# A change to a kernel

A Trainium2 kernel in raw Bass. Each change is traced through the code before it is run; then its result is given, and at the end why.

## The inputs

From the reference program:

~~~python
D_MODEL = 1024
BATCH = 1
SEQ = 512
DEPTH = 2
HEAD_DIM = 64
NSA_HEADS = 8
NSA_KV_GROUPS = 2
NSA_HPG = NSA_HEADS // NSA_KV_GROUPS
NSA_WIDTH = NSA_HEADS * HEAD_DIM
KV_WIDTH = NSA_KV_GROUPS * HEAD_DIM
CMP_BLOCK = 32
CMP_STRIDE = 16
CMP_HIDDEN = 128
SEL_BLOCK = 64
SEL_TOPK = 16
WINDOW = 512
Q_BLOCK = 128
GM_GROUPS = 8
GM_CHUNK = 128
GM_WIDTH = GM_GROUPS * HEAD_DIM
N_BRANCH = 2
D_FF = 2816
ROPE_THETA = 10000.0
EPS = 1e-6
NEG = -1e30
FORCE = 1e4
IN_SIZES = [NSA_WIDTH, 6 * KV_WIDTH, 3 * NSA_HEADS, 2 * GM_WIDTH, D_MODEL, D_MODEL]
IN_WIDTH = sum(IN_SIZES)
IN_SPLITS = np.cumsum(IN_SIZES)[:-1].tolist()
GRID_W = 64
CTX_LEN = 256
N_MIXERS = 2
N_POOL_GROUPS = 4
POOL_WINDOWS = (2, 4, 8, 16)
POOL_GROUP_DIM = D_MODEL // N_POOL_GROUPS
HEAD_DIM_2 = 128
N_Q_HEADS = D_MODEL // HEAD_DIM_2
N_KV_HEADS = 2
Q_PER_KV = N_Q_HEADS // N_KV_HEADS
QKV_DIM = (N_Q_HEADS + 2 * N_KV_HEADS) * HEAD_DIM_2
D_FF_2 = 4 * D_MODEL
N_MOD = 6
N_POOL_LAYERS = (DEPTH + 1) // 2
def setup_inputs(seed=0):
    out = dict(first_inputs(seed))
    for name, value in second_inputs(seed + 1).items():
        if name != "x":
            out[name + "_2"] = value
    return out
def setup_inputs(seed=0):
    import zlib
    import numpy as np
    out = dict(_drawn_inputs(seed))
    spreads = {}
    factors = {'cmp_pe': 7.724,
     'gm_ln_g': 4.613,
     'gm_ln_b': 4.607,
     'gm_bs': 3.21,
     'b_ada_2': 2.676,
     'g_mix_pre_2': 3.464,
     'g_mix_post_2': 2.702,
     'g_mlp_post_2': 2.881,
     'g_q_2': 8.0,
     'g_k_2': 8.0}
    for name, (base, spread) in spreads.items():
        noise = np.random.default_rng([zlib.crc32(name.encode()), seed]).standard_normal(out[name].shape)
        drawn = base * np.exp(spread * noise) if base else spread * noise
        out[name] = __import__('jax').numpy.asarray(drawn.astype(out[name].dtype))
    for name, factor in factors.items():
        out[name] = (out[name] * factor).astype(out[name].dtype)
    return out
~~~

## The kernel

This version passes the check below. Parts that the changes do not touch are left out, as marked.

~~~python
from contextlib import ExitStack
import numpy as np
import concourse.bass as bass
from concourse import mybir
F32 = mybir.dt.float32
F32R = mybir.dt.float32r
BF16 = mybir.dt.bfloat16
ALU = mybir.AluOpType
ACT = mybir.ActivationFunctionType
AX = mybir.AxisListType.X
D = 1024
KT = 8
S = 512
C = 256
NF = 22
NF2 = 32
EPS = 1e-6
ENGINES = ("pe", "act", "dve", "pool", "sp")
def ffn_chunks(nf):
    out, at = [], 0
    while at < nf:
        out.append((at, min(4, nf - at)))
        at += 4
    return out
def plan():
    out = []
    def cols(a, idx, r0, nk, c0, n, w):
        for c in range(c0, c0 + n, w):
            out.append((a, idx, r0, nk, c, min(w, c0 + n - c)))
    def ffn1(l, j):
        cs = ffn_chunks(NF)
        for i, (f0, nf) in enumerate(cs):
            for p in range(0, nf, 2):
                out.append(("ffn_w_in", (l, j), 0, KT, (f0 + p) * 128, 256))
                out.append(("ffn_w_in", (l, j), 0, KT, (NF + f0 + p) * 128, 256))
            for g0, ng in ([cs[i - 1]] if i else []) + ([(f0, nf)] if i == len(cs) - 1 else []):
                cols("ffn_w_out", (l, j), g0 * 128, ng, 0, D, 2048 // ng)
    def ffn2(l):
        cs = ffn_chunks(NF2)
        for i, (f0, nf) in enumerate(cs):
            cols("w_mlp_in_2", (l,), 0, KT, f0 * 128, nf * 128, 256)
            for g0, ng in ([cs[i - 1]] if i else []) + ([(f0, nf)] if i == len(cs) - 1 else []):
                cols("w_mlp_out_2", (l,), g0 * 128, ng, 0, D, 2048 // ng)
    for l in range(2):
# ... lines 45 to 67 left out
def ada_plan():
    out = [(1, l, m, True, False) for l in range(2) for m in range(9)]
    out += [(2, 0, m, True, True) for m in range(6)]
    out += [(2, 1, m, True, m < 2) for m in range(6)]
    return out
VEC = {}
def vec_layout():
    at, out = 0, {}
    for name, n in (("norm_g", 48), ("ada_b", 144), ("final_g", 8), ("b_ada_2", 96), ("g_mix_pre_2", 16),
                    ("g_mix_post_2", 16), ("g_mlp_pre_2", 16), ("g_mlp_post_2", 16), ("pool_scale_2", 8),
                    ("g_q_2", 1), ("g_k_2", 1), ("c", 8), ("c_2", 8), ("c_ctx_2", 8)):
        out[name] = at
        at += n
    return out, at
class Program:
    def __init__(self, nc, ctx):
        self.nc, self.ctx = nc, ctx
        self.queue = {e: [] for e in ENGINES}
        self.count = {e: 0 for e in ENGINES}
        self.sem = {e: ctx.enter_context(nc.semaphore("s_" + e)) for e in ENGINES}
        self.seen = {e: {} for e in ENGINES}
        self.dma_sems = {}
        self.n = 0
    def wait(self, e, *tokens):
        for t in tokens:
            if t is None:
                continue
            if isinstance(t, list):
                self.wait(e, *t)
                continue
            key, sem, val = t
            if self.seen[e].get(key, 0) < val:
                self.seen[e][key] = val
                self.queue[e].append(lambda g, sem=sem, val=val: g.wait_ge(sem, val))
    def op(self, e, fn, *tokens):
        self.wait(e, *tokens)
        self.count[e] += 1
        self.queue[e].append(lambda g, fn=fn, s=self.sem[e]: fn(g).then_inc(s, 1))
        return (e, self.sem[e], self.count[e])
    def quiet(self, e, fn, *tokens):
        self.wait(e, *tokens)
        self.queue[e].append(fn)
    def last(self, e):
        return (e, self.sem[e], self.count[e]) if self.count[e] else None
    def dma(self, e, name, out, in_, *tokens):
        self.wait(e, *tokens)
        if name not in self.dma_sems:
            self.dma_sems[name] = [self.ctx.enter_context(self.nc.semaphore("d_" + name)), 0]
        d = self.dma_sems[name]
        d[1] += 16
        self.queue[e].append(lambda g, s=d[0]: g.dma_start(out, in_).then_inc(s, 16))
        return ("d_" + name, d[0], d[1])
    def everyone(self):
        return [self.last(e) for e in ("pe", "act", "dve", "pool")]
    def barrier(self):
        now = self.everyone()
        for e in ENGINES:
            self.wait(e, now)
    def emit(self, block):
        def run(e):
            def body(g):
                for f in self.queue[e]:
                    f(g)
            return body
        block.tensor(run("pe"))
        block.scalar(run("act"))
        block.vector(run("dve"))
        block.gpsimd(run("pool"))
        block.sync(run("sp"))
def build(nc, A, out):
    ctx = ExitStack()
    P = Program(nc, ctx)
    slots = plan()
    adas = ada_plan()
    VEC, NV = vec_layout()
    names = [0]
    def sb(scope, name, shape, dt=F32):
        names[0] += 1
        return scope.enter_context(nc.sbuf_tensor(f"{name}_{names[0]}", shape, dt))
    with ctx:
        h = sb(ctx, "h", [128, KT, S])
        nH = sb(ctx, "nH", [128, KT, S], F32R)
        nL = sb(ctx, "nL", [128, KT, S], F32R)
        NR, NW, NA = 2, 4, 2
        raw = [sb(ctx, f"raw{i}", [128, 2048]) for i in range(NR)]
        WH = [sb(ctx, f"WH{i}", [128, 2048], F32R) for i in range(NW)]
        WL = [sb(ctx, f"WL{i}", [128, 2048], F32R) for i in range(NW)]
        araw = [sb(ctx, f"araw{i}", [128, 1024]) for i in range(NA)]
        aacc = [sb(ctx, f"aacc{i}", [128, 1024]) for i in range(2)]
        vec = sb(ctx, "vec", [128, NV])
        cs = sb(ctx, "cs", [128, 24])
        mods = sb(ctx, "mods", [128, 38 * 8])
        der = sb(ctx, "der", [128, 2, 32])
        ident = sb(ctx, "ident", [128, 128])
        ones = sb(ctx, "ones", [128, 128])
        epsc = sb(ctx, "epsc", [128, 1])
        tiny = sb(ctx, "tiny", [128, 64])
        banks = [ctx.enter_context(nc.psum_tensor(f"ps{i}", [128, 512], F32)) for i in range(8)]
        class Banks(dict):
            def __init__(self):
                super().__init__({b: None for b in range(8)})
                self.order = list(range(6))
            def __setitem__(self, b, token):
                super().__setitem__(b, token)
                if b < 6:
                    if b in self.order:
                        self.order.remove(b)
                    self.order.append(b)
        bank_free = Banks()
        def take():
            b = bank_free.order.pop(0)
            return b, bank_free[b]
        def mm(out_, lhsT, rhs, start, stop, *tokens, inc=False, **kw):
            f = lambda g: g.matmul(out_, lhsT, rhs, start=start, stop=stop, **kw)
            if inc:
                return P.op("pe", f, *tokens)
            P.quiet("pe", f, *tokens)
        def tr(out_, in_, idn, *tokens, inc=False):
            f = lambda g: g.transpose(out_, in_, idn)
            if inc:
                return P.op("pe", f, *tokens)
            P.quiet("pe", f, *tokens)
        def act(out_, in_, func, *tokens, **kw):
            return P.op("act", lambda g: g.activation(out_, in_, func, **kw), *tokens)
        def tt(out_, a, b, op, *tokens, e="dve"):
            return P.op(e, lambda g: g.tensor_tensor(out_, a, b, op), *tokens)
        def ts(out_, a, s1, s2, op0, op1, *tokens, e="dve"):
            if s2 is None:
                return P.op(e, lambda g: g.tensor_scalar(out_, a, s1, None, op0), *tokens)
            return P.op(e, lambda g: g.tensor_scalar(out_, a, s1, s2, op0, op1), *tokens)
        def stt(out_, a, s, b, op0, op1, *tokens):
            return P.op("dve", lambda g: g.scalar_tensor_tensor(out=out_, in0=a, scalar=s, in1=b, op0=op0, op1=op1),
                        *tokens)
        def cp(e, out_, in_, *tokens):
            if e == "act":
                return act(out_, in_, ACT.Copy, *tokens)
            return P.op(e, lambda g: g.tensor_copy(out_, in_), *tokens)
        t_vec = P.dma("sp", "vec", vec[:, :], A["vec"])
        t_id = P.dma("sp", "ident", ident[:, :], A["ident"])
        t_h = P.dma("sp", "h", h[:, :, :], A["xT"])
        t_ones = P.op("dve", lambda g: g.memset(ones[:, :], 1.0))
        t_eps = P.op("dve", lambda g: g.memset(epsc[:, :], EPS))
        t_cs = act(cs[:, :], vec[:, VEC["c"]:VEC["c"] + 24], ACT.Silu, t_vec)
        for e in ("pe", "act", "dve", "pool"):
            P.wait(e, t_vec, t_id, t_ones, t_eps, t_cs)
        def V(name, i=0, n=8):
            return vec[:, VEC[name] + i:VEC[name] + i + n]
        offs, at = [], 0
        for s in slots:
            offs.append(at)
            at += 128 * s[3] * s[5]
        W = A["wst"]
        st = dict(loaded=0, split=0, used=0)
        t_raw = [None] * len(slots)
        t_hi = [None] * len(slots)
        t_lo = [None] * len(slots)
        t_use = [None] * len(slots)
        def load(k):
            n = slots[k][3] * slots[k][5]
            src = W[offs[k]:offs[k] + 128 * n].rearrange("(p n) -> p n", p=128)
            free = [t_hi[k - NR], t_lo[k - NR]] if k >= NR else None
            t_raw[k] = P.dma("sp", f"raw{k % NR}", raw[k % NR][:, 0:n], src, free)
        def split(k):
            n = slots[k][3] * slots[k][5]
            free = t_use[k - NW] if k >= NW else None
            r, a, b = raw[k % NR], WH[k % NW], WL[k % NW]
            t_hi[k] = act(a[:, 0:n], r[:, 0:n], ACT.Copy, t_raw[k], free)
            t_lo[k] = tt(b[:, 0:n], r[:, 0:n], a[:, 0:n].bitcast(F32), ALU.subtract, t_raw[k], free, t_hi[k])
        def advance():
            done_ = next((i for i in range(st["used"] + 1) if i == st["used"] or t_use[i] is None))
            while st["split"] < min(done_ + NW, len(slots)):
                while st["loaded"] < min(st["split"] + NR, len(slots)):
                    if st["loaded"] >= NR and t_lo[st["loaded"] - NR] is None:
                        break
                    load(st["loaded"])
                    st["loaded"] += 1
                split(st["split"])
                st["split"] += 1
            while st["loaded"] < min(st["split"] + NR, len(slots)):
                load(st["loaded"])
                st["loaded"] += 1
        def slot(want):
            k = st["used"]
            assert slots[k][0] == want, (slots[k], want)
            advance()
            st["used"] += 1
            ada_step()
            _, _, _, nk, _, nc_ = slots[k]
            hi = WH[k % NW][:, 0:nk * nc_].rearrange("p (k c) -> p k c", k=nk)
            lo = WL[k % NW][:, 0:nk * nc_].rearrange("p (k c) -> p k c", k=nk)
            return k, hi, lo, [t_hi[k], t_lo[k]]
        def done(k, tok):
            t_use[k] = tok
        mod_col, c_ = {}, 0
        for b_, l_, m_, a1, a2 in adas:
            mod_col[(b_, l_, m_, 0)] = c_
            c_ += 8
            if a2:
                mod_col[(b_, l_, m_, 1)] = c_
                c_ += 8
        assert c_ <= 38 * 8
        ad = dict(step=0, loaded=0, pend=[])
        t_araw, t_aread, t_acc = {}, {}, [None, None]
        t_red = [None, None]
        acc_i = [0]
        t_mod = {}
        cur = {}
        def ada_load(j):
            t_araw[j] = P.dma("sp", f"araw{j % NA}", araw[j % NA][:, :], A["ast"][j], t_aread.get(j - NA))
        def ada_flush():
            for b, psb, t_pe, m, bias in ad["pend"]:
                t = tt(mods[:, m:m + 8], banks[b][:, 0:8], bias, ALU.add, t_pe)
                bank_free[b] = t
                t_mod[m] = t
            ad["pend"] = []
        def ada_step():
            j = ad["step"]
            if j >= 8 * len(adas):
                ada_flush()
                return
            while ad["loaded"] < min(8 * len(adas), j + NA):
                ada_load(ad["loaded"])
                ad["loaded"] += 1
            b_, l_, m_, a1, a2 = adas[j // 8]
            kt = j % 8
            if kt == 1:
                ada_flush()
            w = araw[j % NA]
            kinds = [0, 1] if a2 else [0]
            for q in kinds:
                if kt == 0:
                    cur[q] = acc_i[0]
                    acc_i[0] = (acc_i[0] + 1) % 2
                a = cur[q]
                col = (0 if b_ == 1 else 8 + 8 * q) + kt
                if kt == 0:
                    t = ts(aacc[a][:, :], w[:, :], cs[:, col:col + 1], None, ALU.mult, None, t_araw[j], t_red[a])
                else:
                    t = stt(aacc[a][:, :], w[:, :], cs[:, col:col + 1], aacc[a][:, :], ALU.mult, ALU.add,
                            t_araw[j], t_acc[a])
                t_acc[a] = t
            t_aread[j] = t
            ad["step"] += 1
            if kt == 7:
                for q in kinds:
                    a = cur[q]
                    b, free = take()
                    for f in range(8):
                        t_pe = mm(banks[b][:, f:f + 1], aacc[a][:, f * 128:f * 128 + 128], ones[:, 0:1], True, True,
                                  free, t_acc[a], inc=(f == 7))
                    t_red[a] = t_pe
                    bias = V("ada_b", l_ * 72 + m_ * 8) if b_ == 1 else V("b_ada_2", l_ * 48 + m_ * 8)
                    ad["pend"].append((b, None, t_pe, mod_col[(b_, l_, m_, q)], bias))
        def mod(b_, l_, m_, q=0):
            m = mod_col[(b_, l_, m_, q)]
            while m not in t_mod:
                if any(p[3] == m for p in ad["pend"]):
                    ada_flush()
                else:
                    ada_step()
            return mods[:, m:m + 8], t_mod[m]
        der_i = [0]
        der_read = [None, None]
        def scaled_gain(g, b_, l_, m_, q=0):
            sh, t1 = mod(b_, l_, m_, q)
            sc, t2 = mod(b_, l_, m_ + 1, q)
            i = der_i[0]
            der_i[0] = 1 - i
            G = der[:, i, 0:8]
            t = stt(G, sc, 1.0, g, ALU.add, ALU.mult, t1, t2, P.last("act"), P.last("dve"), P.last("pool"))
            return G, sh, [t, t1]
        def rstd(scope, tiles, toks, N, dim, pre="n"):
            sq = [sb(scope, f"sq{i}", [128, N]) for i in range(2)]
            ssum = sb(scope, "ssum", [128, N])
            dg = sb(scope, "dg", [128, N])
            t_add = [None] * len(tiles)
            for i, (x, tk) in enumerate(zip(tiles, toks)):
                o = ssum if len(tiles) == 1 else sq[i % 2]
                t = act(o[:, :], x, ACT.Square, tk, t_add[i - 2] if i >= 2 else None)
                if i == 0:
                    t_first = t
                    t_add[0] = t
                elif i == 1:
                    t_add[0] = t_add[1] = tt(ssum[:, :], sq[0][:, :], sq[1][:, :], ALU.add, t_first, t)
                else:
                    t_add[i] = tt(ssum[:, :], ssum[:, :], sq[i % 2][:, :], ALU.add, t, t_add[i - 1])
            t_sum = t_add[-1]
            nt = N // 128
            b, free = take()
            for j in range(nt):
                t = mm(banks[b][:, j:j + 1], ssum[:, j * 128:j * 128 + 128], ones[:, 0:1], True, True,
                       free, t_sum, inc=(j == nt - 1))
            s = sb(scope, "rs", [128, 8])
            t = act(s[:, 0:nt], banks[b][:, 0:nt], ACT.Sqrt, t, bias=epsc[:, 0:1], scale=1.0 / dim)
            bank_free[b] = t
            t = P.op("dve", lambda g: g.reciprocal(s[:, 4:4 + nt], s[:, 0:nt]), t)
            for j in range(nt):
                td = ts(dg[:, j * 128:j * 128 + 128], ident[:, :], s[:, 4 + j:5 + j], None, ALU.mult, None, t)
            b, free = take()
            t = mm(banks[b][:, 0:N], ones[:, :], dg[:, :], True, True, free, td, inc=True)
            return b, t
        def halves(dH, dL, y, tok, free=None):
            t1 = act(dH, y, ACT.Copy, tok, free)
            t2 = tt(dL, y, dH.bitcast(F32), ALU.subtract, tok, t1, free)
            return [t1, t2]
        def normed(tiles, toks, N, G, Sh, t_gs, keep=None):
            outs = []
            with ExitStack() as sc:
                P.barrier()
                b, t_r = rstd(sc, tiles, toks, N, D)
                t_ = [sb(sc, f"t{i}", [128, N]) for i in range(2)]
                y_ = [sb(sc, f"y{i}", [128, N]) for i in range(2)]
                ty = [None] * len(tiles)
                tl = [None] * len(tiles)
                th = [None] * len(tiles)
                for i, x in enumerate(tiles):
                    t, y = t_[i % 2], y_[i % 2]
                    fr = [ty[i - 2], th[i - 2]] if i >= 2 else None
                    t1 = tt(t[:, :], x, banks[b][:, 0:N], ALU.mult, t_r, toks[i], fr)
                    if i == len(tiles) - 1:
                        bank_free[b] = t1
                    sh = Sh[:, i:i + 1] if Sh is not None else None
                    if keep is not None:
                        if sh is None:
                            ty[i] = th[i] = ts(keep(i), t[:, :], G[:, i:i + 1], None, ALU.mult, None, t1, t_gs)
                        else:
                            ty[i] = th[i] = act(keep(i), t[:, :], ACT.Identity, t1, t_gs, scale=G[:, i:i + 1], bias=sh)
                        outs.append(ty[i])
                        continue
                    th[i] = act(nH[:, i, 0:N], t[:, :], ACT.Identity, t1, t_gs, scale=G[:, i:i + 1], bias=sh)
                    ty[i] = ts(y[:, :], t[:, :], G[:, i:i + 1], sh, ALU.mult, ALU.add, t1, t_gs,
                               tl[i - 2] if i >= 2 else None, e="pool")
                    tl[i] = tt(nL[:, i, 0:N], y[:, :], nH[:, i, 0:N].bitcast(F32), ALU.subtract, ty[i], th[i])
                    outs.append([th[i], tl[i]])
            return outs
        def groups(k, hi, lo, tw, xH, xL, tx, N, each=None):
            nk = hi.shape[1]
            res = []
            for c in range(hi.shape[2] // 128):
                b, free = take()
                cc = slice(c * 128, c * 128 + 128)
                for i in range(nk):
                    for n, (w, x) in enumerate(((hi, xH), (hi, xL), (lo, xH))):
                        t = mm(banks[b][:, 0:N], w[:, i, cc], x(i), i == 0 and n == 0, i == nk - 1 and n == 2,
                               free, tw, tx[i], inc=(i == nk - 1 and n == 2))
                res.append((b, t))
                if c == hi.shape[2] // 128 - 1:
                    done(k, t)
                if each:
                    each(c, b, t)
            return res
        def wide(sl, xH, xL, tx, N):
            cols, res = [], []
            for (k, hi, lo, tw) in sl:
                for c in range(hi.shape[2] // 128):
                    b, free = take()
                    cols.append((b, free, k, hi, lo, tw, slice(c * 128, c * 128 + 128)))
            nk = sl[0][1].shape[1]
            toks = {}
            for i in range(nk):
                for b, free, k, hi, lo, tw, cc in cols:
                    for n, (w, x) in enumerate(((hi, xH), (hi, xL), (lo, xH))):
                        t = mm(banks[b][:, 0:N], w[:, i, cc], x(i), i == 0 and n == 0, i == nk - 1 and n == 2,
                               free, tw, tx[i], inc=(i == nk - 1 and n == 2), skip_group_check=True)
                    toks[b] = t
            for b, free, k, *_ in cols:
                res.append((b, toks[b]))
                done(k, toks[b])
            return res
        nHk = lambda N: (lambda i: nH[:, i, 0:N])
        nLk = lambda N: (lambda i: nL[:, i, 0:N])
        def ffn(nf, w_in, w_out, tx, N, gated, sink):
            with ExitStack() as sc:
                P.barrier()
                hH = sb(sc, "hH", [128, 2, 4, N], F32R)
                hL = sb(sc, "hL", [128, 2, 4, N], F32R)
                a_ = [sb(sc, f"a{i}", [128, N]) for i in range(2)]
                y_ = [sb(sc, f"hy{i}", [128, N]) for i in range(2)]
                chunks = ffn_chunks(nf)
                t_hid = {}
                t_out = {}
                rd = [None, None]
                ra = [None, None]
                n_ = [0]
                def hidden(ci):
                    f0, cn = chunks[ci]
                    free_h = t_out.get(ci - 2)
                    for p in range(0, cn, 2):
                        ta, us = {}, {}
                        def first(i, b, t):
                            u = us[i] = n_[0] % 2
                            n_[0] += 1
                            ta[i] = act(a_[u][:, :], banks[b][:, 0:N], ACT.Silu if gated else ACT.Relu, t, ra[u])
                            bank_free[b] = ta[i]
                            if not gated:
                                finish(i, tt(y_[u][:, :], a_[u][:, :], a_[u][:, :], ALU.mult, ta[i], rd[u]))
                        def second(i, b, t):
                            u = us[i]
                            ty = tt(y_[u][:, :], a_[u][:, :], banks[b][:, 0:N], ALU.mult, ta[i], t, rd[u])
                            bank_free[b] = ty
                            finish(i, ty)
                        def finish(i, ty):
                            u = us[i]
                            ra[u] = ty
                            rd[u] = halves(hH[:, ci % 2, p + i, :], hL[:, ci % 2, p + i, :], y_[u][:, :], ty, free_h)
                            t_hid[(ci, p + i)] = rd[u]
                        if ci == 0 and p == 0:
                            res = wide([slot(w_in) for _ in range(2 if gated else 1)], nHk(N), nLk(N), tx, N)
                            for i in range(2):
                                first(i, *res[i])
                            for i in range(2 if gated else 0):
                                second(i, *res[2 + i])
                        else:
                            groups(*slot(w_in), nHk(N), nLk(N), tx, N, first)
                            if gated:
                                groups(*slot(w_in), nHk(N), nLk(N), tx, N, second)
                def outp(ci):
                    f0, cn = chunks[ci]
                    tx_ = [t_hid[(ci, f)] for f in range(cn)]
                    o = 0
                    while o < 8:
                        q = slot(w_out)
                        def each(c, b, t):
                            bank_free[b] = sink(ci == 0, o + c, b, t)
                        res = groups(*q, lambda i: hH[:, ci % 2, i, :], lambda i: hL[:, ci % 2, i, :], tx_, N, each)
                        o += len(res)
                    t_out[ci] = res[-1][1]
                for ci in range(len(chunks)):
                    hidden(ci)
                    if ci:
                        outp(ci - 1)
                outp(len(chunks) - 1)
        th = [t_h] * 8
        htiles = [h[:, i, :] for i in range(8)]
        def add_to_h(gate_of):
            got = []
            def sink(first, o, b, t):
                if not got:
                    got.extend(gate_of())
                gate, t_g = got
                th[o] = stt(h[:, o, :], banks[b][:, :], gate[:, o:o + 1], h[:, o, :], ALU.mult, ALU.add, t, t_g, th[o])
                return th[o]
            return sink
        def ffn_block1(l, j):
            G, Sh, tg = scaled_gain(V("norm_g", (l * 3 + 2 * j) * 8), 1, l, 6 * j)
            tx = normed(htiles, th, S, G, Sh, tg)
            def half_gate():
                g, t_g = mod(1, l, 6 * j + 2)
                gh = der[:, j, 16:24]
                return gh, ts(gh, g, 0.5, None, ALU.mult, None, t_g, P.last("dve"))
            ffn(NF, "ffn_w_in", "ffn_w_out", tx, S, True, add_to_h(half_gate))
        def rope(b, t, N, cosT, sinT, dst, tmp, rot, t_tab, frees):
            for q in range(4):
                d0, s0 = 32 * q, 32 * (q ^ 1)
                tr_ = act(rot[d0:d0 + 32, 0:N], banks[b][s0:s0 + 32, 0:N], ACT.Copy, t, frees)
            t1 = tt(tmp[:, 0:N], banks[b][:, 0:N], cosT, ALU.mult, t, t_tab, frees, tr_)
            bank_free[b] = t1
            t2 = tt(rot[:, 0:N], rot[:, 0:N], sinT, ALU.mult, tr_, t_tab)
            return tt(dst, tmp[:, 0:N], rot[:, 0:N], ALU.add, t1, t2)
# ... lines 527 to 575 left out
                    def each(i, b, t):
                        bank_free[b] = sink(False, o + i, b, t)
                    groups(*q, lambda i: mH[:, i, :], lambda i: mL[:, i, :], t_m, S, each)
            ph.close()
        def attention1(l, tx, yaH, yaL):
# ... lines 581 to 596 left out
            with ExitStack() as sc:
# ... lines 598 to 602 left out
                R = sb(sc, "R", [128, 16, 62])
                RH = sb(sc, "RH", [128, 16, 62], F32R)
                RL = sb(sc, "RL", [128, 16, 62], F32R)
# ... lines 606 to 609 left out
                t_ctab = P.dma("sp", "ctab", ctab[:, :, :], A["crope"])
                t_pe = P.dma("sp", "pe", pe_[:, :, :], A["pe"][l])
                t_w2 = P.dma("sp", "w2", w2[:, :], A["w2"][l])
                t_vt = [None, None]
# ... lines 614 to 618 left out
                for i in range(3):
# ... lines 620 to 634 left out
                    bank_free[b2] = tv
                    bt, free = take()
                    for j in range(4):
                        t_v = tr(banks[bt][:, j * 128:j * 128 + 128], vx[:, j * 128:j * 128 + 128], ident[:, :],
                                 free, tv, inc=(j == 3))
                    t_vt[i - 1] = cp("act", Vt[i - 1][:, :, :], banks[bt][:, :].rearrange("p (a b) -> p a b", a=4), t_v)
                    bank_free[bt] = t_vt[i - 1]
# ... lines 642 to 646 left out
                k, hi, lo, tw = slot("mix_w_in")
                b, free = take()
                for j in range(4):
                    tok_ = slice(j * 128, j * 128 + 128)
                    for i in range(8):
                        for n, (x, w) in enumerate(((nH, hi), (nL, hi), (nH, lo))):
                            t = mm(banks[b][:, j * 32:j * 32 + 24], x[:, i, tok_], w[:, i, 0:24],
                                   i == 0 and n == 0, i == 7 and n == 2, free, tw, tx[i],
                                   inc=(j == 3 and i == 7 and n == 2))
                done(k, t)
                t_gate = act(gate[:, :, :], banks[b][:, 0:128].rearrange("p (a b) -> p a b", a=4)[:, :, 0:24],
# ... lines 658 to 660 left out
                for j in range(2):
# ... lines 662 to 666 left out
                    pb = pe_[:, j, :].unsqueeze(2).broadcast_to([128, 16, 62])
                    tc_ = tt(R[:, :, :], R[:, :, :], pb, ALU.add, tc_, t_pe)
                    r = halves(RH[:, :, :], RL[:, :, :], R[:, :, :], tc_, t_R)
                    k, hi, lo, tw = slot("cmp_w1")
                    b, free = take()
                    for i in range(16):
                        for n, (w, x) in enumerate(((hi, RH), (hi, RL), (lo, RH))):
                            t = mm(banks[b][:, 0:62], w[:, i, :], x[:, i, :], i == 0 and n == 0, i == 15 and n == 2,
                                   free, tw, r, inc=(i == 15 and n == 2))
                    done(k, t)
                    t_R = [t] + r
                    t = act(hc[:, j, :], banks[b][:, 0:62], ACT.Silu, t)
                    bank_free[b] = t
                    if j == 0:
                        b, free = take()
                        t = mm(banks[b][:, 0:62], w2[:, 0:128], hc[:, 0, :], True, True, free, t, t_w2, inc=True)
                        for qd in range(4):
                            d0, s0 = 32 * qd, 32 * (qd ^ 1)
# ... lines 685 to 693 left out
                    else:
                        b, free = take()
                        for g in range(2):
                            t = mm(banks[b][0:31, 64 * g:64 * g + 64], hc[:, 1, 31 * g:31 * g + 31], w2[:, 128:192],
                                   True, True, free, t, t_w2, inc=(g == 1)) or t
                        tz = P.op("dve", lambda g: g.memset(vc[:, :], 0.0))
                        t_vc = cp("dve", vc[0:31, :], banks[b][0:31, 0:128], t, tz)
# ... lines 701 to 703 left out
            PT = [sb(ph, f"PT{i}", [128, S]) for i in range(2)]
# ... lines 705 to 714 left out
            U = len(units)
# ... lines 716 to 723 left out
            def score(u):
                hh, br, qt = units[u]
                hf, g = hh % 2, hh // 4
                ps_ = slice(64 * hf, 64 * hf + 64)
                b, free = take()
                if br == 0:
                    for x in range(4):
                        mm(banks[b][:, 32 * x:32 * x + 32], q[ps_, hh // 2, 128 * x:128 * x + 128], kc[ps_, g, :],
                           x == 0, False, free, wait_c, skip_group_check=True)
                    t = mm(banks[b][:, 0:128], idb[:, :], cneg[:, :], False, True, skip_group_check=True, inc=True)
                    i = ntok["c"] % 2
                    ntok["c"] += 1
# ... lines 736 to 750 left out
                K = (ko if hf == g else ks)[br - 1]
                mm(banks[b][:, 0:nk], q[ps_, hh // 2, 128 * qt:128 * qt + 128], K[ps_, 0:nk], True, False,
                   free, wait_c, skip_group_check=True)
                t = mm(banks[b][:, nk - 128:nk], idb[:, :], negm[:, :], False, True, skip_group_check=True, inc=True)
                i = ntok["i"] % 4
                ntok["i"] += 1
                mx, sm, rr = st_[:, i, 0:1], st_[:, i, 1:2], st_[:, i, 2:3]
                t = P.op("dve", lambda e: e.tensor_reduce(mx, banks[b][:, 0:nk], AX, ALU.max, negate=True),
                         t, p_free.get(i))
                t = act(Pb[i][:, 0:nk], banks[b][:, 0:nk], ACT.Exp, t, bias=mx, accum_out=sm)
                bank_free[b] = t
                t = P.op("dve", lambda e: e.reciprocal(rr, sm), t)
# ... lines 763 to 765 left out
            def turn(u):
                hh, br, qt = units[u]
                t, i = sP[u]
                b, free = take()
                if br == 0:
                    for x in range(4):
                        tp = tr(banks[b][0:32, 128 * x:128 * x + 128], Pc[i][:, x, :], ident[:, :], free, t,
                                inc=(x == 3))
                    pc_free[i] = tp
                    j = ntok["cj"] % 2
# ... lines 776 to 780 left out
                for x in range(qt + 1):
                    tp = tr(banks[b][:, 128 * x:128 * x + 128], Pb[i][:, 128 * x:128 * x + 128], ident[:, :], free, t,
                            inc=(x == qt))
                p_free[i] = tp
                j = ntok["j"] % 2
# ... lines 786 to 790 left out
            def value(u):
# ... lines 792 to 797 left out
                if br == 0:
                    pct_free[j] = mm(banks[ob][ps_, :], vc[:, 64 * g:64 * g + 64], PcT[j][:, :], True, False,
                                     t, o_free[ob], skip_group_check=True, inc=True)
                    return
                for x in range(qt + 1):
                    tp = mm(banks[ob][ps_, 128 * qt:128 * qt + 128], Vt[br - 1][:, x, 64 * g:64 * g + 64],
                            PT[j][:, 128 * x:128 * x + 128], False, last and x == qt, t, skip_group_check=True,
                            inc=(x == qt))
                pt_free[j] = tp
                if last and hf == 1:
# ... lines 808 to 822 left out
        def gmlp(l, tx, ybH, ybL):
            with ExitStack() as sc:
# ... lines 825 to 840 left out
                def each(i, b, t):
                    f = 2 * m + i
                    d = uu[:, f, :] if f < 4 else vf[:, f - 4, :]
                    t = act(d, banks[b][:, :], ACT.Gelu_apprx_tanh, t)
                    bank_free[b] = t
                    if f < 4:
                        t_u[f] = t
                    else:
                        t_v[f - 4] = t
# ... lines 850 to 852 left out
                for tt_ in range(4):
                    b, free = take()
                    for f in range(4):
                        t = tr(banks[b][:, f * 128:f * 128 + 128], vf[:, f, tt_ * 128:tt_ * 128 + 128], ident[:, :],
                               free, t_v[f], inc=(f == 3))
                    s = stt_[:, tt_, :]
                    t0 = t
                    t = P.op("dve", lambda g, s=s, b=b: g.bn_stats(s[:, 0:6], banks[b][:, :]), t)
                    t = P.op("dve", lambda g, s=s: g.bn_aggr(s[:, 6:8], s[:, 0:6]), t)
                    t = act(s[:, 8:9], s[:, 7:8], ACT.Sqrt, t, bias=epsc[:, 0:1])
                    t = P.op("dve", lambda g, s=s: g.reciprocal(s[:, 9:10], s[:, 8:9]), t)
                    t = ts(vn[:, tt_, :], banks[b][:, :], s[:, 6:7], s[:, 9:10], ALU.subtract, ALU.mult, t)
# ... lines 865 to 868 left out
                for f in range(4):
                    b, free = take()
                    for hf in range(2):
                        for tt_ in range(4):
                            g = 2 * f + hf
                            t = mm(banks[b][64 * hf:64 * hf + 64, tt_ * 128:tt_ * 128 + 128],
                                   vn[:, tt_, 64 * g:64 * g + 64], wT[:, g, :], tt_ == 0, tt_ == 3, free, t_w, t_n[tt_],
                                   skip_group_check=True, inc=(hf == 1 and tt_ == 3))
                    v = vf[:, f, :].rearrange("p (a b) -> p a b", a=4)
                    t = tt(v, banks[b][:, :].rearrange("p (a b) -> p a b", a=4),
# ... lines 879 to 919 left out
                def sink(first, o, b, t):
                    if first:
                        tm[o] = cp("dve", ma[:, o, :], banks[b][:, 0:N], t)
                    else:
                        tm[o] = tt(ma[:, o, :], ma[:, o, :], banks[b][:, 0:N], ALU.add, t, tm[o])
                    return tm[o]
# ... lines 926 to 928 left out
        def pool_block(x, tx_, N, q, cnt):
            G, Sh, tg = scaled_gain(V("g_mix_pre_2"), 2, 0, 0, q)
            with ExitStack() as sc:
# ... lines 932 to 944 left out
                for f in range(8):
                    g = f // 2
                    src, t, lo, hi = hp[:, f, :], [tn[f], t_z], 0, N + 16
                    for lev in range(g + 1):
                        a = 1 if lev == 0 else 2 ** (lev - 1)
                        b_ = 0 if lev == 0 else 2 ** (lev - 1)
                        lo, hi = lo + a, hi - b_
                        d = s_[lev % 2]
                        t = tt(d[:, lo:hi], src[:, lo - a:hi - a], src[:, lo + b_:hi + b_], ALU.add, t, prev)
                        src = d
                    o = s_[(g + 1) % 2]
# ... lines 956 to 974 left out
        T = S + C
        G, Sh, tg = scaled_gain(V("g_mix_pre_2", 8), 2, 1, 0, 1)
        with ExitStack() as ph:
# ... lines 978 to 982 left out
            Q = sb(ph, "Q", [128, 8, S])
# ... lines 984 to 994 left out
            def head_norm(b, t, N, dst, gain, roped):
# ... lines 996 to 998 left out
                bank_free[b] = [t0, t1]
                b1, free = take()
                for j in range(nt):
                    t = mm(banks[b1][:, j:j + 1], ssq[:, j * 128:j * 128 + 128], ones[:, 0:1], True, True, free, t1,
                           inc=(j == nt - 1))
                t = act(srs[:, 0:nt], banks[b1][:, 0:nt], ACT.Sqrt, t, bias=epsc[:, 0:1], scale=1.0 / 128)
                bank_free[b1] = t
                t = P.op("dve", lambda g: g.reciprocal(srs[:, 4:4 + nt], srs[:, 0:nt]), t)
                for j in range(nt):
                    td = ts(sdg[:, j * 128:j * 128 + 128], ident[:, :], srs[:, 4 + j:5 + j], None, ALU.mult, None, t)
                b2_, free = take()
                t = mm(banks[b2_][:, 0:N], ones[:, :], sdg[:, 0:N], True, True, free, td, inc=True)
                if not roped:
                    t = tt(dst, qx[:, 0:N], banks[b2_][:, 0:N], ALU.mult, t, t0)
                    bank_free[b2_] = t
# ... lines 1014 to 1026 left out
            def values(b, t, N, hd, base):
                tv = cp("act", vT[:, 0:N], banks[b][:, 0:N], t, fr["vT"])
                bank_free[b] = tv
                bt, free = take()
                for j in range(N // 128):
                    t = tr(banks[bt][:, j * 128:j * 128 + 128], vT[:, j * 128:j * 128 + 128], ident[:, :], free, tv,
                           inc=(j == N // 128 - 1))
                fr["vT"] = t
                t = cp("dve", Vtk[:, base:base + N // 128, hd * 128:hd * 128 + 128],
                       banks[bt][:, 0:N].rearrange("p (a b) -> p a b", b=128), t)
                bank_free[bt] = t
                t_V.append(t)
# ... lines 1039 to 1046 left out
            for m in range(4):
                for i, (b, t) in enumerate(groups(*slot("w_qkv_2"), nHk(S), nLk(S), tx, S)):
                    t_Q[2 * m + i] = head_norm(b, t, S, Q[:, 2 * m + i, :], gq, True)
            for i, (b, t) in enumerate(groups(*slot("w_qkv_2"), nHk(S), nLk(S), tx, S)):
                t_K.append(head_norm(b, t, S, KTt[:, i, C:T], gk, True))
            for i, (b, t) in enumerate(groups(*slot("w_qkv_2"), nHk(S), nLk(S), tx, S)):
                values(b, t, S, i, 2)
# ... lines 1054 to 1056 left out
            PT = sb(ph, "PTb", [128, 2, T])
            yo = sb(ph, "yo2", [128, 2, S])
            st2 = sb(ph, "st2", [128, 4, 8])
            SC = 128 ** -0.5
# ... lines 1061 to 1066 left out
            def score2(u):
# ... lines 1068 to 1072 left out
                for part, (c0, n) in enumerate(((0, 384), (384, 384))):
                    b, free = take()
                    t = mm(banks[b][:, 0:n], Q[:, hh, 128 * qt:128 * qt + 128], KTt[:, kv, c0:c0 + n], True, True,
                           free, t_K, t_Q[hh], inc=True)
                    bk.append(b)
                    tk.append(P.op("dve", lambda g, o=(m1, m2)[part], b=b, n=n: g.tensor_reduce(
                        o, banks[b][:, 0:n], AX, ALU.max), t, p_free.get(i)))
                t = tt(mm_, m1, m2, ALU.max, tk)
                t = ts(mm_, mm_, -SC, None, ALU.mult, None, t)
                ta = act(Pb[i][:, 0:384], banks[bk[0]][:, 0:384], ACT.Exp, t, bias=mm_, scale=SC, accum_out=s1)
                bank_free[bk[0]] = ta
                tb = act(Pb[i][:, 384:768], banks[bk[1]][:, 0:384], ACT.Exp, t, bias=mm_, scale=SC, accum_out=s2)
                bank_free[bk[1]] = tb
                t = tt(rr, s1, s2, ALU.add, ta, tb)
# ... lines 1087 to 1089 left out
            def turn2(u):
                i, j = u % 3, u % 2
                t = []
                for part in range(2):
                    b, free = take()
                    for x in range(3):
                        c = 3 * part + x
                        tp = tr(banks[b][:, 128 * x:128 * x + 128], Pb[i][:, 128 * c:128 * c + 128], ident[:, :],
                                free, sP[u], inc=(x == 2))
                    e = "act" if part else "dve"
                    tq = cp(e, PT[:, j, 384 * part:384 * part + 384], banks[b][:, 0:384], tp, pt_free.get(j))
# ... lines 1101 to 1104 left out
            def value2(u):
                hh, qt = units[u]
                kv, j, ob = hh // 4, u % 2, 6 + hh % 2
                for x in range(6):
                    tp = mm(banks[ob][:, 128 * qt:128 * qt + 128], Vtk[:, x, 128 * kv:128 * kv + 128],
                            PT[:, j, 128 * x:128 * x + 128], qt == 0 and x == 0, qt == 3 and x == 5, sT[u], t_V,
                            o_free[ob] if qt == 0 else None, skip_group_check=True, inc=(x == 5))
                pt_free[j] = tp
                if qt == 3:
# ... lines 1114 to 1118 left out
            U = len(units)
# ... lines 1120 to 1133 left out
                def each(i, b, t):
                    tm[2 * m + i] = cp("act", ym[:, 2 * m + i, :], banks[b][:, :], t)
                    bank_free[b] = tm[2 * m + i]
# ... lines 1137 to 1141 left out
        P.wait("sp", t_end)
        assert st["used"] == len(slots), (st, len(slots))
        block = ctx.enter_context(nc.Block())
        P.emit(block)
def tables():
# ... lines 1147 to 1152 left out
    def rope(pos):
        ang = (pos.astype(f)[None, :] * inv[p % 32][:, None]).astype(f)
        return np.cos(ang).astype(f), (np.sin(ang).astype(f) * sign).astype(f)
# ... lines 1156 to 1173 left out
    c["cneg"] = cn.reshape(128, 128)
    row = np.ones((128, 4), f)
    row[:31, 0] = 0.0
    c["rowok"] = row
# ... lines 1178 to 1184 left out
_IN = {"ident": (128, 128), "rope1": (128, 4, S), "crope": (128, 2, 32), "rope2": (128, 2, S), "msk": (128, 128),
       "rowok": (128, 4), "cnt": (128, 4, S), "cntc": (128, 4, C)}
def kernel(**inputs):
# ... lines 1188 to 1191 left out
    I = {k: np.asarray(v) for k, v in inputs.items()}
# ... lines 1193 to 1199 left out
    def fm(a):
        r, n = a.shape
        return np.ascontiguousarray(a.T.reshape(n // 128, 128, r).transpose(1, 0, 2))
# ... lines 1203 to 1205 left out
    for a, idx, r0, nk, c0, n in plan():
        w = I[a][idx]
        if a == "cmp_w1":
            b = w.reshape(2, 16, 64, 128).transpose(0, 2, 1, 3)
        elif a == "w_pool_2":
            b = w.reshape(8, 128, 256).transpose(1, 0, 2)
        else:
# ... lines 1213 to 1215 left out
    parts = []
    for b_, l, m, _, _ in ada_plan():
        w = I["ada_w" if b_ == 1 else "w_ada_2"][l][:, m * 1024:(m + 1) * 1024]
        parts.append(w.reshape(8, 128, 1024))
    arrays["ast"] = np.concatenate(parts)
# ... lines 1221 to 1231 left out
    A = {}
    for n, a in arrays.items():
        A[n] = nc.dram_tensor(f"in_{n}", a.shape, _mybir.dt.from_np(a.dtype), kind="ExternalInput").ap()
    out = nc.dram_tensor("out_0", (128, 8, S), F32, kind="ExternalOutput").ap()
# ... lines 1236 to 1240 left out
~~~

## The check

Each version is built for the chip and then run in the instruction-level simulator with its race detector on. The run must end, and the outputs must be finite and agree with the reference within bounds. A version can fail by a data race, a semaphore race, a deadlock, NaN or inf, wrong values, a read of memory that it has not written, or a refusal by the build. The simulator fills memory that was never written with NaN and refuses most reads of bytes that still belong to an earlier tile.

## Change 1, to the kernel above

~~~diff
--- before.py
+++ after.py
@@ -266,7 +266,7 @@
                 mod_col[(b_, l_, m_, 1)] = c_
                 c_ += 8
         assert c_ <= 38 * 8
-        ad = dict(step=0, loaded=0, pend=[])
+        ad = dict(step=0, loaded=0, red=[], pend=[])
         t_araw, t_aread, t_acc = {}, {}, [None, None]
         t_red = [None, None]
         acc_i = [0]
@@ -283,14 +283,18 @@
         def ada_step():
             j = ad["step"]
             if j >= 8 * len(adas):
-                ada_flush()
+                if not ad["red"]:
+                    ada_flush()
+                ada_reduce()
                 return
             while ad["loaded"] < min(8 * len(adas), j + NA):
                 ada_load(ad["loaded"])
                 ad["loaded"] += 1
             b_, l_, m_, a1, a2 = adas[j // 8]
             kt = j % 8
-            if kt == 1:
+            if kt == (0 if len(ad["red"]) > 1 else 1):
+                ada_reduce()
+            if kt == 3:
                 ada_flush()
             w = araw[j % NA]
             kinds = [0, 1] if a2 else [0]
@@ -309,19 +313,23 @@
             t_aread[j] = t
             ad["step"] += 1
             if kt == 7:
-                for q in kinds:
-                    a = cur[q]
-                    b, free = take()
-                    for f in range(8):
-                        t_pe = mm(banks[b][:, f:f + 1], aacc[a][:, f * 128:f * 128 + 128], ones[:, 0:1], True, True,
-                                  free, t_acc[a], inc=(f == 7))
-                    t_red[a] = t_pe
-                    bias = V("ada_b", l_ * 72 + m_ * 8) if b_ == 1 else V("b_ada_2", l_ * 48 + m_ * 8)
-                    ad["pend"].append((b, None, t_pe, mod_col[(b_, l_, m_, q)], bias))
+                ad["red"] = [(cur[q], b_, l_, m_, q) for q in kinds]
+        def ada_reduce():
+            for a, b_, l_, m_, q in ad["red"]:
+                b, free = take()
+                for f in range(8):
+                    t_pe = mm(banks[b][:, f:f + 1], aacc[a][:, f * 128:f * 128 + 128], ones[:, 0:1], True, True,
+                              free, t_acc[a], inc=(f == 7))
+                t_red[a] = t_pe
+                bias = V("ada_b", l_ * 72 + m_ * 8) if b_ == 1 else V("b_ada_2", l_ * 48 + m_ * 8)
+                ad["pend"].append((b, None, t_pe, mod_col[(b_, l_, m_, q)], bias))
+            ad["red"] = []
         def mod(b_, l_, m_, q=0):
             m = mod_col[(b_, l_, m_, q)]
             while m not in t_mod:
-                if any(p[3] == m for p in ad["pend"]):
+                if any(mod_col[r[1:]] == m for r in ad["red"]):
+                    ada_reduce()
+                elif any(p[3] == m for p in ad["pend"]):
                     ada_flush()
                 else:
                     ada_step()
~~~

### Trace

Step 1. The diff, in order.
- `ad` gains a list `red`.
- The exhausted branch of `ada_step` flushes only if `red` is empty, then calls `ada_reduce()`.
- The normal branch calls `ada_reduce()` at `kt == 0` if `red` holds more than one entry, else at `kt == 1`. The flush moves from `kt == 1` to `kt == 3`.
- At `kt == 7` the eight matmuls are no longer issued; `red` receives `(cur[q], b_, l_, m_, q)`.
- The new `ada_reduce` takes a bank per entry, issues the eight matmuls on `aacc[a]`, sets `t_red[a]`, appends to `pend` and empties `red`.
- `mod` calls `ada_reduce` when the wanted column is in `red`.
Buffers touched: `aacc[0..1]`, rotating PSUM banks 0 to 5, `mods`. Semaphores: those of PE and DVE through tokens, and that of ACT where `free` is an ACT token. No shape changes and no space is added.

Step 2. The exhausted branch and `mod`. After the last step `red` holds one entry, since `(2, 1, 5)` has `a2` false. A later call finds `red` non-empty, skips the flush and reduces; the call after that flushes. In `mod`, `mod_col[r[1:]]` has key `(b_, l_, m_, q)`, which is the key form of `mod_col`. A wanted column goes red, pend, `t_mod`, so the `while` ends. `ada_reduce` is a closure of `build`, defined before the first call runs. This closes.

Step 3. Banks. An entry takes its bank in `ada_reduce` and gives it back in `ada_flush` through `bank_free[b] = t`. Formerly the bank was held from `kt == 7` to the next `kt == 1`, two steps; now from `kt` 0 or 1 to 3, two or three steps. At most two are held. `wide` takes at most four more after its slots are stepped, which gives six of the six in `order`. In this respect `order.pop(0)` does not run dry in the printed ffn. The attention lines that hold further banks are partly left out and are not judged.

Step 4. A single group followed by a single group. `adas` begins with 18 entries with `a2` False, so entry n uses accumulator n % 2. Entry 0 fills `aacc[0]` in steps 0 to 7. Step 8 (`kt == 0`) has `len(red) == 1`, so no reduction yet; it writes `aacc[1]`. Step 9 reduces `aacc[0]`, waiting on `t_acc[0]` from step 7. Step 9's `stt` writes `aacc[1]`, another buffer. Step 16 writes `aacc[0]` again with `t_red[0]`, set at step 9. The write is ordered after the matmul reads, closed by the token `t_red[a]` in `ts(aacc[a]...)`.

Step 5. A double group followed by any group. At the next `kt == 0`, `len(red) == 2`, so `ada_reduce` runs before the `for q in kinds` loop. Both `t_red` tokens are fresh when `ts` takes them. The change from `(2, 1, 1)` to `(2, 1, 2)` is of this kind. Closed by the order of these lines.

Step 6. A single group followed by a double group. It happens once: entry 17 is `(1, 1, 8, True, False)`, entry 18 is `(2, 0, 0, True, True)`. Entry 17 uses accumulator 17 % 2 = 1, and at step 143 `red = [(1, 1, 1, 8, 0)]`; `acc_i` is 0.
Step 144: `kt = 0`, `len(red) = 1`, so the test is `0 == 1` and nothing is reduced. `kinds = [0, 1]`: `cur[0] = 0`, `cur[1] = 1`. For q = 1 the `ts` overwrites `aacc[1]`, guarded by `t_red[1]`, which dates from entry 15. The unreduced sum of entry 17 is lost, and `t_acc[1]` becomes the token of this `ts`.
Step 145: `kt = 1`, so `ada_reduce` queues eight matmuls that read `aacc[1]`, waiting on `t_acc[1]` of step 144. Then the loop queues `stt(aacc[1] ... aacc[1])`, waiting only on `t_araw[145]` and `t_acc[1]`.

Step 7. Is the `stt` of step 145 ordered after those matmul reads? `t_red[1]` is now the fresh PE token, but only the `kt == 0` branch takes it; the `stt` line lists `t_araw[j], t_acc[a]`. The PE token was created a few lines earlier in the same call, so no earlier DVE instruction can have waited on it. The flush that waits on `t_pe` comes at `kt == 3`, later in DVE order. In the other direction the matmuls wait for step 144 only. PE therefore reads `aacc[1]` while DVE rewrites it, with nothing between them. The Trainium skill's architecture page says engines run in parallel and synchronize only through semaphores, and that unsynchronized access to the same memory is a hazard.

Step 8. Can a call to `mod` empty `red` between steps 143 and 144? Only `mod(1, 1, 8)` matches that column, and the printed caller is `half_gate` in `ffn_block1(1, 1)`. It would need to be called before step 144 has run. `plan` is partly left out, so the count uses printed parts only. The first `scaled_gain` forces 16 steps before any slot. One `ffn1` has 22 input slots and 11 output slots, 33 in all. `IN_WIDTH` is 512 + 768 + 24 + 1024 + 1024 + 1024 = 4376, and a full-depth slot holds 2048 / 8 = 256 columns, so a mixer needs at least 18 slots, and 2 more for `cmp_w1`. If the layers of the first network run in order, the gate is asked for after 33 + 20 + 33 + 33 + 20 + 8 = 147 slots, and with 16 that is at least 163 steps. If the second network's blocks came between, asking for a `(2, 0, ...)` column would itself drive the steps past 144. In either order step 144 runs with `red` still holding one entry.

Step 9. Further effects of the same place. The matmuls would sum a partial product of `(2, 0, 0)` q = 1 and store it as the gate of `(1, 1, 8)`, so the values are wrong too. The later write of `aacc[1]` is finite data, so no NaN follows by itself. Every PE wait is on a DVE token queued earlier, so no cycle appears.

Step 10. Weighing. Two faults come from one place: the lost sum of entry 17, which shows only when the outputs are compared, and the unordered pair of step 145, PE reading and DVE writing `aacc[1]`. The pair has no semaphore on any schedule and is met while the program runs, before any output exists. The forecast is that the race detector stops this version on `aacc1`; wrong values in the half gate of the second layer rank behind it.

Verdict before the run: it fails with a data race (chance of passing: 3 in 100).

### Result

The version failed with a data race.

~~~text
RaceCondition: Single-core race (core 0)
WRITE(aacc1_17) without proper synchronization with prior op READ(aacc1_17) which is PE instruction #6792, but this WRITE is only synchronized with PE instructions through #6791.
Prior Instruction I-7458 :  PE Matmult wait:S[s_dve]>=1080 out=[dt.float32@ps2_set:[[512, 128], [1, 1]]] in=[dt.float32@ones_23_set:[[128, 128], [1, 1]], dt.float32@aacc1_17_set:[[1024, 128], [1, 128]]] start_tensor_calc=True stop_tensor_calc=True tile_size=(128, 128) tile_position=(0, 0) 
Current Instruction I-24122 : DVE TensorScalarPtr wait:S[s_dve]>=1080 out=[dt.float32@aacc1_17_set:[[1024, 128], [1, 1024]]] in=[dt.float32@araw1_15_set:[[1024, 128], [1, 1024]], dt.float32@cs_19_set+17:[[24, 128], [1, 1]], dt.float32@aacc1_17_set:[[1024, 128], [1, 1024]]] op0=AluOpType.mult reverse0=False op1=AluOpType.add reverse1=False apply_transpose=False is_tensor_scalar_addr=False is_scalar_tensor_tensor=True is_tensor_tensor_scan=False negate_second_output=False  update:S[s_dve]++1
~~~

## Trying a fix

Steps 6 and 7 found this. `cs` offset 17 is q = 1 at `kt` 1, hence step 145; the PE read and the DVE write of `aacc1_17` both wait only for `s_dve` 1080. A repair must reduce a lone entry before a double group begins.

~~~diff
--- before.py
+++ after.py
@@ -293,5 +293,5 @@
             b_, l_, m_, a1, a2 = adas[j // 8]
             kt = j % 8
-            if kt == (0 if len(ad["red"]) > 1 else 1):
+            if kt == (0 if a2 or len(ad["red"]) > 1 else 1):
                 ada_reduce()
             if kt == 3:
~~~

At step 144 `a2` is true, so the eight matmuls read entry 17's sum before the loop, and the `ts` on `aacc[1]` waits on the fresh `t_red[1]`. Other transitions keep their order, and a later `kt == 1` finds nothing left. The one affected bank is held one step longer, still within the count of two. The remaining risk is bank pressure in left-out lines, which the first fault could have hidden; a pass is expected. Chance of passing: 90 in 100.

The patched version passed the check.

The pass confirms the order at the boundary; the patched version was not run on a chip. The patch cures the fault and shortens the deferral by one step for entry 17's single sum only, which is now reduced at `kt == 0`. The try's "both wait only for `s_dve` 1080" is true of the waits that the message prints; by the code the `stt` also waits on `t_araw[145]`, which does not order the pair. The try's "before a double group begins" is stricter than needed: a check before each `ts` that calls `ada_reduce` when `red` holds that accumulator would also do.

## Why change 1 failed

An accumulator may be rewritten only after the matmuls that read its last sum have been queued and a wait orders the write after them. In the passing kernel they were issued at `kt == 7`, so the next `ts` on that accumulator took a fresh `t_red[a]`. In the change, entry 17's matmuls were queued at step 145, after that `ts`, and the `stt` that follows them does not take `t_red[a]`. The Trainium skill's architecture page says engines synchronize only through semaphores, so a chip would be harmed too; the lost sum spoils the gate in any order.

The trace in hindsight. The forecast was right; steps 6 and 7 decided it. Step 8 is false in "after 33 + 20 + 33 + 33 + 20 + 8 = 147 slots": `slot(w_out)` precedes the sink that asks for the gate, so the same sum gives 148, and with 16 steps 164; its conclusion stands. Step 4 overlooks `mod` in "Step 9 reduces `aacc[0]`": if the first `scaled_gain` runs before any slot, as step 8 counts, `mod(1, 0, 0)` calls `ada_reduce` right after step 7, and step 9 finds `red` empty; the order that step 4 infers still holds. Step 9 is false in "Every PE wait is on a DVE token queued earlier": `free` can be an ACT token, as in `bank_free[b] = ta[i]`. Step 8 leaned on the left-out `plan` lines for slot order; the reported write settles that `red` was still full when step 145 began. The second fault, entry 17's lost sum, is not in the patched version, which reduces at step 144 first. Its effect on the values was not run alone.

To carry over. When a reduction of rotating accumulators is deferred, check at every group boundary, and above all where the group size changes, that it is issued before the next write to the same accumulator and that this write is ordered after its reads. Size the deferral by what the next group takes, as well as by what is pending.
